# A change to a kernel

A Trainium2 kernel in raw Bass. Each change is traced through the code before it is run; then its result is given, and at the end why.

## The inputs

From the reference program:

~~~python
D_MODEL = 1024
BATCH = 1
SEQ = 1024
DEPTH = 2
GRID_W = 64
CTX_LEN = 256
Q_BLOCK = 128
ROPE_BASE = 10000.0
RMS_EPS = 1e-6
LN_EPS = 1e-5
MLA_HEADS = 8
MLA_Q_LORA = 384
MLA_KV_LORA = 256
MLA_NOPE = 64
MLA_ROPE = 32
MLA_V = 64
MLA_QK = MLA_NOPE + MLA_ROPE
MLA_SCALE = MLA_QK ** -0.5
HEAD_DIM = 64
GQA_HEADS = 8
GQA_KV_HEADS = 2
GQA_GROUP = GQA_HEADS // GQA_KV_HEADS
GQA_SCALE = HEAD_DIM ** -0.5
MIX_WIDTH = MLA_HEADS * MLA_V + GQA_HEADS * HEAD_DIM
IN_SPLITS = (MLA_Q_LORA,
             MLA_Q_LORA + MLA_KV_LORA,
             MLA_Q_LORA + MLA_KV_LORA + MLA_ROPE,
             MLA_Q_LORA + MLA_KV_LORA + MLA_ROPE + GQA_HEADS * HEAD_DIM,
             MLA_Q_LORA + MLA_KV_LORA + MLA_ROPE + (GQA_HEADS + GQA_KV_HEADS) * HEAD_DIM)
IN_COLS = MLA_Q_LORA + MLA_KV_LORA + MLA_ROPE + (GQA_HEADS + 2 * GQA_KV_HEADS) * HEAD_DIM
N_GROUPS = 4
EXPERTS_PER_GROUP = 8
N_EXPERTS = N_GROUPS * EXPERTS_PER_GROUP
TOP_K = 2
D_FF_EXPERT = 512
MOE_BLOCK = 128
def setup_inputs(seed: int = 0) -> dict:
    key = jax.random.key(seed)
    ks = jax.random.split(key, 26)
    f32 = jnp.float32
    L, D = DEPTH, D_MODEL
    def nrm(k, shape, scale):
        return jax.random.normal(k, shape, f32) * scale
    return {
        "x": nrm(ks[0], (BATCH, SEQ, D), 1.0),
        "c": nrm(ks[1], (BATCH, D), 1.0),
        "ctx": nrm(ks[2], (BATCH, CTX_LEN, D), 1.0),
        "c_ctx": nrm(ks[3], (D,), 1.0),
        "w_ada": nrm(ks[4], (L, D, 6 * D), D ** -0.5),
        "b_ada": nrm(ks[5], (L, 6 * D), 0.02),
        "w_in": nrm(ks[6], (L, D, IN_COLS), D ** -0.5),
        "g_q_a": 1.0 + nrm(ks[7], (L, MLA_Q_LORA), 0.02),
        "w_q_b": nrm(ks[8], (L, MLA_Q_LORA, MLA_HEADS * MLA_QK), MLA_Q_LORA ** -0.5),
        "g_kv_a": 1.0 + nrm(ks[9], (L, MLA_KV_LORA), 0.02),
        "w_kv_b": nrm(ks[10], (L, MLA_KV_LORA, MLA_HEADS * (MLA_NOPE + MLA_V)), MLA_KV_LORA ** -0.5),
        "g_gqa_q": 1.0 + nrm(ks[11], (L, HEAD_DIM), 0.02),
        "g_gqa_k": 1.0 + nrm(ks[12], (L, HEAD_DIM), 0.02),
        "w_o": nrm(ks[13], (L, MIX_WIDTH, D), MIX_WIDTH ** -0.5 * BETA),
        "ln1_g": 1.0 + nrm(ks[14], (L, D), 0.02),
        "ln1_b": nrm(ks[15], (L, D), 0.02),
        "w_router_grp": nrm(ks[16], (L, D, N_GROUPS), D ** -0.5),
        "b_router_grp": nrm(ks[17], (L, N_GROUPS), 0.01),
        "w_router_exp": nrm(ks[18], (L, D, N_EXPERTS), D ** -0.5),
        "b_router_exp": nrm(ks[19], (L, N_EXPERTS), 0.01),
        "w_gate": nrm(ks[20], (L, N_EXPERTS, D, D_FF_EXPERT), D ** -0.5),
        "w_up": nrm(ks[21], (L, N_EXPERTS, D, D_FF_EXPERT), D ** -0.5),
        "w_down": nrm(ks[22], (L, N_EXPERTS, D_FF_EXPERT, D), D_FF_EXPERT ** -0.5 * BETA),
        "ln2_g": 1.0 + nrm(ks[23], (L, D), 0.02),
        "ln2_b": nrm(ks[24], (L, D), 0.02),
    }
def setup_inputs(seed=0):
    import zlib
    import numpy as np
    out = dict(_drawn_inputs(seed))
    spreads = {}
    factors = {'ctx': 4.284,
     'g_q_a': 8.0,
     'g_kv_a': 8.0,
     'g_gqa_q': 8.0,
     'g_gqa_k': 8.0,
     'b_router_grp': 8.0,
     'b_router_exp': 6.266}
    for name, (base, spread) in spreads.items():
        noise = np.random.default_rng([zlib.crc32(name.encode()), seed]).standard_normal(out[name].shape)
        drawn = base * np.exp(spread * noise) if base else spread * noise
        out[name] = __import__('jax').numpy.asarray(drawn.astype(out[name].dtype))
    for name, factor in factors.items():
        out[name] = (out[name] * factor).astype(out[name].dtype)
    return out
~~~

## The kernel

This version passes the check below. Parts that the changes do not touch are left out, as marked.

~~~python
import numpy as np
import concourse.bass as bass
from concourse import mybir
from contextlib import ExitStack, contextmanager
F32 = mybir.dt.float32
I32 = mybir.dt.int32
F32R = mybir.dt.float32r
ALU = mybir.AluOpType
ACT = mybir.ActivationFunctionType
AX = mybir.AxisListType
P = 128
D = 1024
SEQ = 1024
CTX = 256
DEPTH = 2
KC = D // P
CT = CTX // P
LT = SEQ // P
NT = CT + LT
# ... lines 20 to 34 left out
NGRP, PER, NE, TOPK, FF = 4, 8, 32, 2, 512
# ... lines 36 to 41 left out
NB = n_blocks(NT)
NJ = NB + NB % 2 + 2
FAR = 1 << 20
class Chain:
    def __init__(self, eng, sem):
        self.eng, self.sem, self.base, self.n = eng, sem, 0, 0
    def start(self, base):
        self.base, self.n = base, 0
    def step(self, ins):
        ins.then_inc(self.sem, 1)
        self.n += 1
        return self.base + self.n
    def link(self, ins):
        self.eng.wait_ge(self.sem, self.step(ins) + 1)
# ... lines 56 to 66 left out
def projections(nc, A, S, C, layer):
# ... lines 68 to 70 left out
    with ExitStack() as cx:
        new_semaphore = cx.enter_context(semaphores(nc))
        def sb(name, shape, dt=F32):
            return cx.enter_context(nc.sbuf_tensor(f"{name}{layer}", shape, dt))
        def sem(name, start=1):
            return new_semaphore(f"{name}{layer}", start)
# ... lines 77 to 84 left out
        hT = sb("hT", [P, KC, P])
# ... lines 86 to 111 left out
        if first_layer:
# ... lines 113 to 119 left out
            ad_small, ad_bias, ad_clear, row_clear, silu_done = sem("ad_small"), sem("ad_bias", 0), sem("ad_clear"), sem("row_clear"), sem("silu_done")
            mod_turned, mod_taken, ad_stored = sem("mod_turned"), sem("mod_taken"), sem("ad_stored")
        w_loaded, x_loaded = sem("w_loaded"), sem("x_loaded")
        prep = sem("prep", 0)
        t_full, freed, hi_done = sem("t_full"), [sem("freed0"), sem("freed1")], sem("hi_done")
# ... lines 125 to 130 left out
        block = cx.enter_context(nc.Block())
# ... lines 132 to 140 left out
        def _(sp):
# ... lines 142 to 170 left out
        def _(pool):
# ... lines 172 to 213 left out
        def _(act):
# ... lines 215 to 307 left out
        def _(dve):
# ... lines 309 to 377 left out
            def ad_take(step):
# ... lines 379 to 381 left out
                row = ad_row[:, bass.ds(step, 1), :].rearrange("p a n -> p (a n)")
# ... lines 383 to 423 left out
        def _(pe):
            ident = C["ident"]
# ... lines 426 to 528 left out
def attention(nc, S, C, layer):
# ... lines 530 to 535 left out
        for half in range(2):
# ... lines 537 to 541 left out
    def place(u):
# ... lines 543 to 563 left out
    turns = list(early)
# ... lines 565 to 579 left out
    with ExitStack() as cx:
        new_semaphore = cx.enter_context(semaphores(nc))
        def sb(n, shape, dt=F32):
            return cx.enter_context(nc.sbuf_tensor(f"at_{n}{layer}", shape, dt))
        def sem(n):
            return new_semaphore(f"at_{n}{layer}", 0)
# ... lines 586 to 601 left out
        k_loaded, g_loaded, v_loaded = [sem(f"k_loaded{s}") for s in range(2)], sem("g_loaded"), sem("v_loaded")
# ... lines 603 to 607 left out
        block = cx.enter_context(nc.Block())
# ... lines 609 to 615 left out
        def _(sp):
# ... lines 617 to 675 left out
        def _(pe):
# ... lines 677 to 701 left out
            def turn(v):
# ... lines 703 to 706 left out
                nc.tensor.transpose(sc[0:2 * na, 1280:1408], nm[:, v % 3, 0:2 * na], C["ident"][:, :]).then_inc(nm_full, 1)
# ... lines 708 to 728 left out
            def values(u, k):
                pair, t0, na, kb, nq = place(u)
                j = AT[u] + k
                if j == 0:
                    pe.wait_ge(v_loaded, 16)
# ... lines 734 to 774 left out
        def _(act):
# ... lines 776 to 784 left out
            def take_values(u):
# ... lines 786 to 789 left out
                nc.scalar.activation(raw[:, u % 2, 0:nq], op[:, 0:nq], ACT.Copy).then_inc(op_taken, 1)
            def take_sums(u):
                nq = U[u][2] * P
                act.wait_ge(r_full, u + 1)
                nc.scalar.activation(den[:, u % 2, 0:nq], op[:, 0:nq], ACT.Copy).then_inc(den_taken, 1)
            def take_row(v):
# ... lines 796 to 800 left out
                nc.scalar.activation(nmT[0:2 * na, n % 2, :], sc[0:2 * na, 1280:1408], ACT.Copy).then_inc(nm_out, 1)
            ones = C["ones"][:, 0:1]
            for s in range(2):
                nc.scalar.activation(km[QK:QK + 1, s, 0].rearrange("p h n -> p (h n)"),
                                     ones[QK:QK + 1, :].to_broadcast([1, 2 * NT * P]), ACT.Copy).then_inc(ones_set, 1)
            nc.scalar.activation(kl[HD:HD + 1, :, :].rearrange("p h n -> p (h n)"),
                                 ones[HD:HD + 1, :].to_broadcast([1, H_KV * NT * P]), ACT.Copy).then_inc(ones_set, 1)
# ... lines 808 to 821 left out
        def _(dve):
            def maximum(v, s):
                kb = U[v][3]
                dve.wait_ge(a_full, A_NO[v, s] + 1)
                nc.vector.tensor_reduce(nm[:, v % 3, s:s + 1], score_bank(A_NO[v, s])[:, 0:kb * P], AX.X, ALU.max, negate=True).then_inc(max_done, 1)
            def accumulate(u, k):
# ... lines 828 to 838 left out
                nc.vector.tensor_tensor(out, before, pt[:, j % PT, :, 0:nq], ALU.add).then_inc(acc_done, 1)
# ... lines 840 to 863 left out
        def _(pool):
            for u in range(len(U)):
                nq = U[u][2] * P
                pool.wait_ge(inv_done, pieces_done(u))
                if u >= 2:
                    pool.wait_ge(o_stored[u % 2], 16 * (u // 2))
                nc.gpsimd.tensor_tensor(ot[:, u % 2, 0:U[u][2], :].rearrange("p a n -> p (a n)"), raw[:, u % 2, 0:nq],
                                        rinv[:, u % 2, 0:nq], ALU.mult).then_inc(ot_ready, 1)
# ... lines 872 to 880 left out
def pool_rstd(nc, pool, C, mv, veps, rstd, mv_ready, eps_done, rstd_ready, t):
    pool.wait_ge(mv_ready, t + 2)
    nc.gpsimd.tensor_tensor(veps[:, :], mv[:, 1:2], C["eps"][:, 15:16], ALU.add).then_inc(eps_done, 1)
    pool.wait_ge(eps_done, t + 2)
    nc.gpsimd.tensor_tensor(rstd[:, :], veps[:, :], C["mhalf"][:, 0:1], ALU.pow).then_inc(rstd_ready, 1)
def mix_and_route(nc, A, S, C, LG, layer, stream):
    first, end = (0, CT) if stream == 0 else (CT, NT)
    n_tiles = end - first
    NR = NGRP + NE
    name = f"{'ctx' if stream == 0 else 'lat'}{layer}"
    with ExitStack() as cx:
        new_semaphore = cx.enter_context(semaphores(nc))
        def sb(n, shape):
            return cx.enter_context(nc.sbuf_tensor(f"mr_{n}_{name}", shape, F32))
        def sem(n, start=1):
            return new_semaphore(f"mr_{n}_{name}", start)
        w_o = sb("w_o", [P, KC, D])
        w_r = sb("w_r", [P, KC, NR])
        b_r = sb("b_r", [P, NR])
        bc = sb("bc", [P, 5, D])
        ot = sb("ot", [P, KC, P])
        xt = sb("xt", [P, D])
        oT = sb("oT", [P, KC, P])
# ... lines 904 to 909 stand in the diff
        veps = sb("veps", [P, 1])
        rstd = sb("rstd", [P, 1])
        filler = sb("filler", [P, 1])
        tp = [cx.enter_context(nc.psum_tensor(f"mr_tp{b}_{name}", [P, 4, P], F32)) for b in range(2)]
        mp = cx.enter_context(nc.psum_tensor(f"mr_mp_{name}", [P, D], F32))
        rp = cx.enter_context(nc.psum_tensor(f"mr_rp_{name}", [P, 512], F32))
        w_loaded, v_loaded, o_loaded, x_loaded = sem("w_loaded"), sem("v_loaded", 0), sem("o_loaded"), sem("x_loaded")
# ... lines 917 to 920 left out
        x1_ready, h_ready, out_stored = sem("x1_ready"), sem("h_ready"), sem("out_stored")
        block = cx.enter_context(nc.Block())
        STEPS = 9
        def row(ap, t):
            return ap.rearrange("(t p) n -> t p n", p=P)[bass.ds(t + first, 1)].rearrange("a p n -> p (a n)")
        @block.sync
        def _(sp):
            def load(t):
                sp.dma_start(ot[:, :, :], S["o_s"][bass.ds(t + first, 1)].rearrange("a p c n -> p (a c) n")).then_inc(o_loaded, 16)
            load(0)
            sp.dma_start(w_o[:, :, :], A["w_o"][layer].rearrange("(a p) n -> p a n", p=P)).then_inc(w_loaded, 16)
            with sp.Fori(1, n_tiles) as t:
                sp.wait_ge(o_taken, t + 1)
                load(t)
        @block.gpsimd
        def _(pool):
            for n, part in enumerate((2, 3, 4)):
                c0 = layer * 6 * D + part * D
# ... lines 939 to 946 stand in the diff
                pool_rstd(nc, pool, C, mv, veps, rstd, mv_ready, eps_done, rstd_ready, t)
        @block.scalar
        def _(act):
            def take_o(t):
                act.wait_ge(o_loaded, 16 * (t + 1) + 1)
                act.wait_ge(mix_full, 2 * t + 1)
                nc.scalar.activation(oT[:, :, :], ot[:, :, :], ACT.Copy).then_inc(o_taken, 1)
            def take_h(t):
                act.wait_ge(t_full, 2 * t + 2)
                nc.scalar.activation(hT[:, 0:4, :], tp[0][:, :, :], ACT.Copy).then_inc(t_act, 1)
            def load_x(t):
# ... lines 958 to 961 left out
                act.dma_start(xt[:, :], src).then_inc(x_loaded, 16)
            def store(t):
                act.wait_ge(x1_ready, t + 2)
                act.dma_start(row(S["x_s"], t), x1[:, :]).then_inc(out_stored, 16)
                act.wait_ge(h_ready, t + 2)
                act.dma_start(row(S["h_s"], t), h[:, :]).then_inc(out_stored, 16)
# ... lines 968 to 979 left out
        def _(pe):
# ... lines 981 to 984 left out
                        ins = nc.tensor.transpose(tp[b][:, k, :], src[:, bass.ts(4 * b + k, P)], C["ident"][:, :])
# ... lines 986 to 995 left out
            def route(t, taken):
                pe.wait_ge(h_ready, t + 2)
# ... lines 998 to 1004 left out
            pe.wait_ge(v_loaded, 144)
# ... lines 1006 to 1012 left out
        def _(dve):
            ch = Chain(dve, steps)
            def take_h(t):
                dve.wait_ge(t_full, 2 * t + 3)
                nc.vector.tensor_copy(hT[:, 4:8, :], tp[1][:, :, :]).then_inc(t_dve, 1)
            def norm(t):
# ... lines 1019 to 1024 left out
                dve.wait_ge(x_loaded, 16 * (t + 1) + 1)
                ch.link(nc.vector.scalar_tensor_tensor(u[:, :], xt[:, :], ALPHA, u[:, :], ALU.mult, ALU.add))
                def rs(ins):
                    ins.then_inc(mv_ready, 1)
                    dve.wait_ge(mv_ready, t + 2)
                    dve.wait_ge(rstd_ready, t + 2)
                    dve.wait_ge(out_stored, 32 * t + 1)
# ... lines 1032 to 1040 stand in the diff
                                                b_r[:, :], ALU.add))
            dve.wait_ge(v_loaded, 144)
            ch.link(nc.vector.tensor_scalar(bc[:, 2, :], bc[:, 2, :], 1.0, None, ALU.add))
            norm(0)
            with dve.Fori(1, n_tiles) as t:
                take_h(t - 1)
# ... lines 1047 to 1052 left out
def routing(nc, S, C, R, layer):
    t0 = 0 if layer < DEPTH - 1 else CT
    nt = NT - t0
    nb = n_blocks(nt)
    MAXB = nt
    with ExitStack() as cx:
        new_semaphore = cx.enter_context(semaphores(nc))
        def sb(n, shape, dt=F32):
# ... lines 1061 to 1068 stand in the diff
        q = sb("q", [P, nt])
        pstar = sb("pstar", [P, nt])
        e2 = sb("e2", [P, nt])
        r = sb("r", [P, nt, PER])
        ex = sb("ex", [P, nt, NGRP])
        ohg = sb("ohg", [P, nt, NGRP])
# ... lines 1075 to 1079 left out
        big = sb("big", [P, NE * max(NE, nj)])
        nbk = sb("nbk", [P, NE])
        endb = sb("endb", [P, NE])
        start = sb("start", [P, NE])
        total = sb("total", [P, NE])
        pos = sb("pos", [P, nt, NE])
# ... lines 1086 to 1092 stand in the diff
        ids = cx.enter_context(nc.psum_tensor(f"rt_ids{layer}", [P, 512], F32))
        pp = cx.enter_context(nc.psum_tensor(f"rt_pp{layer}", [P, 512], F32))
        tt = cx.enter_context(nc.psum_tensor(f"rt_tt{layer}", [P, 512], F32))
        step, shifted, exps = sem("step"), sem("shifted"), sem("exps")
        cnt_ready, prefix_done = sem("cnt_ready"), sem("prefix_done")
        slots_ready, ids_done, tables = sem("slots_ready"), sem("ids_done"), sem("tables")
        block = cx.enter_context(nc.Block())
        LG = R["lg"][:, t0:NT, :]
        @block.sync
        def _(sp):
            for k, tile in T.items():
                sp.dma_start(tile[(slice(None),) * len(tile.shape)], C["dram"][k]).then_inc(tables, 16)
        @block.scalar
        def _(act):
            act.wait_ge(shifted, 2)
            nc.scalar.activation(ex[:, :, :], ex[:, :, :], ACT.Exp).then_inc(exps, 1)
            act.wait_ge(shifted, 3)
            nc.scalar.activation(e2[:, :], e2[:, :], ACT.Exp).then_inc(exps, 1)
        @block.tensor
        def _(pe):
            pe.wait_ge(cnt_ready, 2)
            for j in range(nt):
                for i in range(j):
                    nc.tensor.matmul(pp[:, j * NE:(j + 1) * NE], C["ones"][:, :], cnt[:, i, :], start=(i == 0), stop=False)
                nc.tensor.matmul(pp[:, j * NE:(j + 1) * NE], C["tri"][:, :], cnt[:, j, :], start=(j == 0), stop=True)
            for i in range(nt):
                ins = nc.tensor.matmul(tt[:, 0:NE], C["ones"][:, :], cnt[:, i, :], start=(i == 0), stop=(i == nt - 1))
            ins.then_inc(prefix_done, 1)
            pe.wait_ge(slots_ready, 2)
            for k in range(TOPK):
                for t in range(nt):
                    ins = nc.tensor.matmul(ids[:, 0:nj], at_slot[:, k, t, :], in_step[:, k, t, :],
                                           start=(k == 0 and t == 0), stop=(k == TOPK - 1 and t == nt - 1))
            ins.then_inc(ids_done, 1)
        @block.vector
        def _(dve):
# ... lines 1129 to 1140 left out
            dve.wait_ge(tables, 16 * len(T) + 1)
            ch.link(V.tensor_reduce(m[:, :], lg, AX.X, ALU.max))
            V.tensor_tensor(ex[:, :, :], lg, wide(m[:, :], NGRP), ALU.subtract).then_inc(shifted, 1)
# ... lines 1144 to 1150 left out
            V.tensor_tensor(e2[:, :], m2[:, :], m1[:, :], ALU.subtract).then_inc(shifted, 1)
# ... lines 1152 to 1156 left out
            V.tensor_tensor(cnt[:, :, :], e_of[0], e_of[1], ALU.add).then_inc(cnt_ready, 1)
# ... lines 1158 to 1172 left out
            ch.link(V.tensor_tensor(b3, nbk[:, :].unsqueeze(1).to_broadcast([P, NE, NE]), T["upto"][:, :, :], ALU.mult))
# ... lines 1174 to 1177 left out
                                    start[:, :].unsqueeze(1).to_broadcast([P, nt, NE]), ALU.add))
            for k in range(TOPK):
                ch.link(V.tensor_tensor(cnt[:, :, :], pos[:, :, :], e_of[k], ALU.mult))
                ch.link(V.tensor_reduce(dest[:, k, :], cnt[:, :, :], AX.X, ALU.add))
            ch.link(V.tensor_copy(desti[:, :, :], dest[:, :, :]))
            ch.link(V.tensor_single_scalar(desti[:, :, :], desti[:, :, :], P - 1, ALU.bitwise_and))
# ... lines 1184 to 1200 stand in the diff
            ch.link(V.tensor_scalar(nobody[:, :], ids[:, 0:nj], 0.0, float(FAR), ALU.is_equal, ALU.mult))
            ch.link(V.scalar_tensor_tensor(R["dst"][:, 0:nj], ids[:, 0:nj], -1.0, nobody[:, :], ALU.add, ALU.add))
            ch.link(V.tensor_single_scalar(R["src"][:, 0:nj], R["dst"][:, 0:nj], 1, ALU.arith_shift_right))
def experts(nc, A, S, C, R, layer):
    nb = n_blocks(NT if layer < DEPTH - 1 else LT)
    turns = (nb + 1) // 2
# ... lines 1207 to 1290 stand in the diff
                if k == 0:
                    pe.wait_ge(x_loaded[u], 16 * loads)
                for c in range(4):
                    ins = nc.tensor.transpose(tx[k][:, c, :], xb[:, u, bass.ts(4 * k + c, P)], C["ident"][:, :])
# ... lines 1295 to 1315 stand in the diff
                for u in range(2):
                    b = 2 * i + u
# ... lines 1318 to 1385 stand in the diff
            for p in range(4):
                low(0, 0, p)
            with dve.Fori(0, turns) as i:
# ... lines 1389 to 1402 stand in the diff
def combine(nc, A, S, C, R, layer, out):
    last = layer == DEPTH - 1
    t0 = CT if last else 0
    nt = NT - t0
    with ExitStack() as cx:
        new_semaphore = cx.enter_context(semaphores(nc))
        def sb(n, shape):
            return cx.enter_context(nc.sbuf_tensor(f"cb_{n}{layer}", shape, F32))
        def sem(n, start=1):
            return new_semaphore(f"cb_{n}{layer}", start)
        y = sb("y", [P, nt, TOPK, D])
        bc = sb("bc", [P, 4, D])
# ... lines 1415 to 1422 left out
        gathered, w_loaded, x_loaded = [sem(f"gathered{t}", 0) for t in range(nt)], sem("w_loaded"), sem("x_loaded")
        steps, mv_ready, eps_done, rstd_ready = sem("steps"), sem("mv_ready"), sem("eps_done"), sem("rstd_ready")
        x_used, x2_ready, out_stored = sem("x_used"), sem("x2_ready"), sem("out_stored")
        block = cx.enter_context(nc.Block())
        STEPS = 7
        @block.gpsimd
        def _(pool):
            for t in range(nt):
                pool_rstd(nc, pool, C, mv, veps, rstd, mv_ready, eps_done, rstd_ready, t)
        @block.sync
        def _(sp):
            c0 = layer * 6 * D + 5 * D
            ys = S["y_s"].rearrange("(t p k) n -> t p k n", p=P, k=TOPK)
            sp.dma_start(y[:, 0], ys[t0]).then_inc(gathered[0], 16)
            sp.dma_start(bc[:, 0, :], S["ada"][0, c0:c0 + D].partition_broadcast(P)).then_inc(w_loaded, 16)
            sp.dma_start(bc[:, 1, :], S["ada"][1, c0:c0 + D].partition_broadcast(P)).then_inc(w_loaded, 16)
            sp.dma_start(bc[:, 2, :], A["ln2_g"][layer].partition_broadcast(P)).then_inc(w_loaded, 16)
            sp.dma_start(bc[:, 3, :], A["ln2_b"][layer].partition_broadcast(P)).then_inc(w_loaded, 16)
            xs = S["x_s"].rearrange("(t p) n -> t p n", p=P)
            dst = (out[0] if last else S["x_s"]).rearrange("(t p) n -> t p n", p=P)
            for t in range(1, nt):
                sp.dma_start(y[:, t], ys[t + t0]).then_inc(gathered[t], 16)
            with sp.Fori(0, nt) as t:
                sp.wait_ge(x_used, t + 1)
                sp.dma_start(xt[:, :], xs[bass.ds(t + t0, 1)].rearrange("a p n -> p (a n)")).then_inc(x_loaded, 16)
                sp.wait_ge(x2_ready, t + 2)
                sp.dma_start(dst[bass.ds(t, 1)].rearrange("a p n -> p (a n)"), x2[:, :]).then_inc(out_stored, 16)
            sp.wait_ge(out_stored, 16 * nt + 1)
        @block.vector
        def _(dve):
            ch = Chain(dve, steps)
            dve.wait_ge(w_loaded, 65)
            for gate, first, n in ((0, 0, CT), (1, CT, LT)):
                if last and gate == 0:
                    continue
                done = 0 if last else first
                for i in range(n):
                    t = i + done
                    dve.wait_ge(gathered[t], 16)
                    ch.start((i + done) * STEPS)
                    dve.wait_ge(x2_ready, t + 1)
                    w = [R["wt"][:, k, bass.ds(t, 1)] for k in range(TOPK)]
                    ya, yc = (y[:, t, k, :] for k in range(TOPK))
                    ch.link(nc.vector.tensor_scalar(u[:, :], ya, w[0], None, ALU.mult))
                    ch.link(nc.vector.scalar_tensor_tensor(u[:, :], yc, w[1], u[:, :], ALU.mult, ALU.add))
                    ch.link(nc.vector.tensor_tensor(u[:, :], u[:, :], bc[:, gate, :], ALU.mult))
                    dve.wait_ge(x_loaded, 16 * (t + 1) + 1)
                    nc.vector.scalar_tensor_tensor(u[:, :], xt[:, :], ALPHA, u[:, :], ALU.mult, ALU.add).then_inc(x_used, 1)
                    dve.wait_ge(x_used, t + 2)
                    def rs(ins):
                        ins.then_inc(mv_ready, 1)
                        dve.wait_ge(mv_ready, t + 2)
                        dve.wait_ge(rstd_ready, t + 2)
                        dve.wait_ge(out_stored, 16 * t + 1)
                        return rstd[:, 0:1]
                    norm_steps(nc, dve, ch, u, stats, mv, rs, bc[:, 2, :], bc[:, 3, :], x2[:, :], filler[:, :]).then_inc(x2_ready, 1)
                    assert ch.n == STEPS
CONSTS = ("ident", "tri", "ones", "mhalf", "eps")
def backbone(nc, A, consts, out, stop=None):
    S = {}
    def dram(name, shape):
# ... lines 1484 to 1493 left out
    dram("y_s", [NT * P * TOPK, D])
    with ExitStack() as cx:
        C = {k: cx.enter_context(nc.sbuf_tensor(f"c_{k}", list(consts[k].shape), F32)) for k in CONSTS}
        C["dram"] = consts
        R = {"lg": cx.enter_context(nc.sbuf_tensor("logits", [P, NT, NGRP + NE], F32)),
# ... lines 1499 to 1504 stand in the diff
            @block.sync
            def _(sp):
                for k in CONSTS:
                    n = len(consts[k].shape)
                    at = (slice(None),) * n
                    sp.dma_start(C[k][at], consts[k]).then_inc(loaded, 16)
                sp.wait_ge(loaded, 16 * len(CONSTS))
        for layer in range(DEPTH):
# ... lines 1513 to 1534 left out
def constants():
# ... lines 1536 to 1539 left out
    c["eps"] = np.full((P, 16), RMS_EPS, f)
    c["eps"][:, 15] = LN_EPS
    def all_rows(v):
        return np.ascontiguousarray(np.broadcast_to(np.asarray(v, f), (P,) + np.shape(v)))
    c["rev"] = all_rows(np.arange(PER, 0, -1))
# ... lines 1545 to 1550 stand in the diff
    e = np.arange(NE)
    c["upto"] = all_rows(e[:, None] >= e[None, :])
    pos = np.arange(SEQ)
    rc = np.stack([pos // GRID_W, pos % GRID_W]).astype(f)
    for name, dim in (("rope_mla", ROPE), ("rope_gqa", HD)):
        half = dim // 2
# ... lines 1557 to 1567 left out
def kernel(**inputs):
# ... lines 1569 to 1571 left out
    arrays, A, consts = {}, {}, {}
    for name in _INS:
        a = np.ascontiguousarray(inputs[name])
        arrays[f"in_{name}"] = a
        A[name] = nc.dram_tensor(f"in_{name}", a.shape, mybir.dt.from_np(a.dtype), kind="ExternalInput").ap()
    for name, a in constants().items():
        arrays[f"const_{name}"] = a
        consts[name] = nc.dram_tensor(f"const_{name}", a.shape, F32, kind="ExternalInput").ap()
# ... lines 1580 to 1583 left out
~~~

## The check

Each version is built for the chip and then run in the instruction-level simulator with its race detector on. The run must end, and the outputs must be finite and agree with the reference within bounds. A version can fail by a data race, a semaphore race, a deadlock, NaN or inf, wrong values, a read of memory that it has not written, or a refusal by the build. The simulator fills memory that was never written with NaN and refuses most reads of bytes that still belong to an earlier tile.

## Change 1, to the kernel above

~~~diff
--- before.py
+++ after.py
@@ -904,6 +904,7 @@
         u = sb("u", [P, D])
         x1 = sb("x1", [P, D])
         h = sb("h", [P, D])
+        hs = sb("hs", [P, D])
         hT = sb("hT", [P, KC, P])
         stats = sb("stats", [P, 2, 6])
         mv = sb("mv", [P, 2])
@@ -939,8 +940,8 @@
                 pool.dma_start(bc[:, n, :], S["ada"][stream, c0:c0 + D].partition_broadcast(P)).then_inc(v_loaded, 16)
             pool.dma_start(bc[:, 3, :], A["ln1_g"][layer].partition_broadcast(P)).then_inc(v_loaded, 16)
             pool.dma_start(bc[:, 4, :], A["ln1_b"][layer].partition_broadcast(P)).then_inc(v_loaded, 16)
-            pool.dma_start(w_r[:, :, 0:NGRP], A["w_router_grp"][layer].rearrange("(a p) n -> p a n", p=P)).then_inc(v_loaded, 16)
-            pool.dma_start(w_r[:, :, NGRP:NR], A["w_router_exp"][layer].rearrange("(a p) n -> p a n", p=P)).then_inc(v_loaded, 16)
+            pool.dma_start(w_r[:, :, 0:NGRP], A["w_router_grp"][layer].rearrange("(p a) n -> p a n", a=KC)).then_inc(v_loaded, 16)
+            pool.dma_start(w_r[:, :, NGRP:NR], A["w_router_exp"][layer].rearrange("(p a) n -> p a n", a=KC)).then_inc(v_loaded, 16)
             pool.dma_start(b_r[:, 0:NGRP], A["b_router_grp"][layer].partition_broadcast(P)).then_inc(v_loaded, 16)
             pool.dma_start(b_r[:, NGRP:NR], A["b_router_exp"][layer].partition_broadcast(P)).then_inc(v_loaded, 16)
             with pool.Fori(0, n_tiles) as t:
@@ -1032,9 +1033,10 @@
                     return rstd[:, 0:1]
                 norm_steps(nc, dve, ch, u, stats, mv, rs, bc[:, 3, :], bc[:, 4, :], x1[:, :], filler[:, :]).then_inc(x1_ready, 1)
                 dve.wait_ge(x1_ready, t + 2)
-                ch.link(nc.vector.tensor_tensor(h[:, :], x1[:, :], bc[:, 2, :], ALU.mult))
+                ch.link(nc.vector.tensor_tensor(hs[:, :], x1[:, :], bc[:, 2, :], ALU.mult))
                 assert ch.n == STEPS - 1
-                nc.vector.tensor_tensor(h[:, :], h[:, :], bc[:, 1, :], ALU.add).then_inc(h_ready, 1)
+                nc.vector.tensor_tensor(h[:, :].rearrange("p (a q) -> p q a", a=KC), hs[:, :].rearrange("p (q a) -> p q a", a=KC),
+                                        bc[:, 1, :].rearrange("p (q a) -> p q a", a=KC), ALU.add).then_inc(h_ready, 1)
             def logits(t):
                 dve.wait_ge(r_full, t + 2)
                 ch.step(nc.vector.tensor_tensor(LG[:, bass.ds(t + first, 1), :].rearrange("p a n -> p (a n)"), rp[:, 0:NR],
@@ -1061,8 +1063,8 @@
             return cx.enter_context(nc.sbuf_tensor(f"rt_{n}{layer}", shape, dt))
         def sem(n, start=1):
             return new_semaphore(f"rt_{n}{layer}", start)
-        T = {k: sb(f"t_{k}", list(C["dram"][k].shape)) for k in ("rev", "edges", "upto", "step_no", "slot", "row")}
-        nj = nb + 3
+        T = {k: sb(f"t_{k}", list(C["dram"][k].shape)) for k in ("rev", "edges", "upto", "odd", "half", "step_no", "slot", "place", "row")}
+        nj = nb + nb % 2 + 2
         m = sb("m", [P, nt])
         m1 = sb("m1", [P, nt])
         m2 = sb("m2", [P, nt])
@@ -1086,7 +1088,10 @@
         dest = sb("dest", [P, TOPK, nt])
         desti = sb("desti", [P, TOPK, nt], I32)
         off = sb("off", [P, TOPK, nt])
+        steps_half = sb("steps_half", [P, 1])
+        first = sb("first", [P, nj])
         expert = sb("expert", [P, nj])
+        again = sb("again", [P, nj])
         at_slot = sb("at_slot", [P, TOPK, nt, P])
         in_step = sb("in_step", [P, TOPK, nt, nj])
         nobody = sb("nobody", [P, nj])
@@ -1184,17 +1189,29 @@
             ch.link(V.tensor_copy(off[:, :, :], desti[:, :, :]))
             ch.link(V.tensor_tensor(dest[:, :, :], dest[:, :, :], off[:, :, :], ALU.subtract))
             filled = endb[:, NE - 1:NE]
+            ch.link(V.tensor_tensor(again[:, :], T["step_no"][:, 0:nj], filled.to_broadcast([P, nj]), ALU.is_lt))
+            b2 = again[:, :].rearrange("p (j s) -> p s j", s=2)[:, 0, :]
+            ch.link(V.tensor_reduce(steps_half[:, :], b2, AX.X, ALU.add))
+            ch.link(V.scalar_tensor_tensor(first[:, :], T["odd"][:, 0:nj], steps_half[:, 0:1], T["half"][:, 0:nj], ALU.mult, ALU.add))
+            ch.link(V.tensor_tensor(again[:, :], T["step_no"][:, 0:nj], filled.to_broadcast([P, nj]), ALU.is_ge))
+            ch.link(V.scalar_tensor_tensor(first[:, :], again[:, :], float(FAR), first[:, :], ALU.mult, ALU.add))
             V.tensor_tensor(at_slot[:, :, :, :], off[:, :, :].unsqueeze(3).to_broadcast([P, TOPK, nt, P]),
                             T["slot"][:, :].unsqueeze(1).unsqueeze(1).to_broadcast([P, TOPK, nt, P]), ALU.is_equal)
             ch.link(V.tensor_tensor(in_step[:, :, :, :], dest[:, :, :].unsqueeze(3).to_broadcast([P, TOPK, nt, nj]),
-                                    T["step_no"][:, 0:nj].unsqueeze(1).unsqueeze(1).to_broadcast([P, TOPK, nt, nj]), ALU.is_equal))
+                                    first[:, :].unsqueeze(1).unsqueeze(1).to_broadcast([P, TOPK, nt, nj]), ALU.is_equal))
             V.tensor_tensor(in_step[:, :, :, :], in_step[:, :, :, :],
                             T["row"][:, :, t0:NT].unsqueeze(3).to_broadcast([P, TOPK, nt, nj]), ALU.mult).then_inc(slots_ready, 1)
             b3 = big[:, 0:NE * nj].rearrange("p (b e) -> p b e", e=NE)
             ch.link(V.tensor_tensor(b3, endb[:, :].unsqueeze(1).to_broadcast([P, nj, NE]),
-                                    T["step_no"][:, 0:nj].unsqueeze(2).to_broadcast([P, nj, NE]), ALU.is_le))
+                                    first[:, :].unsqueeze(2).to_broadcast([P, nj, NE]), ALU.is_le))
             ch.link(V.tensor_reduce(expert[:, :], b3, AX.X, ALU.add))
-            ch.link(V.tensor_scalar(expert[:, :], expert[:, :], float(NE - 1), None, ALU.min))
+            ch.link(V.tensor_scalar(expert[:, :], expert[:, :], float(NE - 1), float(layer * NE), ALU.min, ALU.add))
+            ch.link(V.tensor_tensor(nobody[:, 2:nj], expert[:, 2:nj], expert[:, 0:nj - 2], ALU.is_equal))
+            ch.link(V.tensor_tensor(again[:, 2:nj], again[:, 2:nj], nobody[:, 2:nj], ALU.add))
+            ch.link(V.tensor_scalar(again[:, :], again[:, :], float(FAR), None, ALU.mult))
+            ch.link(V.scalar_tensor_tensor(again[:, :], expert[:, :], float(2 * P), again[:, :], ALU.mult, ALU.add))
+            for k in range(2):
+                ch.step(V.tensor_scalar(R["wi"][:, k, 0:nj], again[:, :], T["place"][:, k:k + 1], None, ALU.add))
             ch.step(V.tensor_scalar(R["blk"][:, 0:1], filled, 1.0 / P, None, ALU.mult))
             ch.step(V.tensor_copy(R["blk"][:, 1:nj + 1], expert[:, :]))
             dve.wait_ge(ids_done, 2)
@@ -1207,84 +1224,80 @@
     FC = FF // P
     PK = 4
     LO0 = 5
+    PIECES, USES = 6, 5
     with ExitStack() as cx:
         new_semaphore = cx.enter_context(semaphores(nc))
         def sb(n, shape, dt=F32):
             return cx.enter_context(nc.sbuf_tensor(f"ex_{n}{layer}", shape, dt))
         def sem(n, start=1):
             return new_semaphore(f"ex_{n}{layer}", start)
-        wr = sb("wr", [P, 2, 4, PK, FF])
+        wr = sb("wr", [P, 2, PIECES, PK, FF])
         wh = sb("wh", [P, 4, PK, FF], F32R)
         wl = sb("wl", [P, 4, PK, FF], F32R)
-        wd = sb("wd", [P, 2, FC, D])
         xb = sb("xb", [P, 2, D])
         xh = sb("xh", [P, KC, P], F32R)
         xl = sb("xl", [P, KC, P], F32R)
         sg = sb("sg", [P, FF])
-        hm = sb("hm", [P, FF])
-        hT = sb("hT", [P, FC, P])
+        hm = sb("hm", [P, FC, P])
+        hh = sb("hh", [P, FC, P], F32R)
+        hl = sb("hl", [P, FC, P], F32R)
         y = sb("y", [P, 2, D])
         tx = [cx.enter_context(nc.psum_tensor(f"ex_tx{b}_{layer}", [P, 4, P], F32)) for b in range(2)]
         th = [cx.enter_context(nc.psum_tensor(f"ex_th{b}_{layer}", [P, 4, P], F32)) for b in range(2)]
         gp = cx.enter_context(nc.psum_tensor(f"ex_gp{layer}", [P, FF], F32))
         vp = cx.enter_context(nc.psum_tensor(f"ex_vp{layer}", [P, FF], F32))
         yp = cx.enter_context(nc.psum_tensor(f"ex_yp{layer}", [P, D], F32))
-        raw_full = [[sem(f"raw_full{u}{p}") for p in range(4)] for u in range(2)]
-        d_loaded = [sem(f"d_loaded{u}") for u in range(2)]
+        raw_full = [[sem(f"raw_full{u}{p}", 0) for p in range(PIECES)] for u in range(2)]
         x_loaded = [sem(f"x_loaded{u}", 0) for u in range(2)]
         hi_done, lo_done, piece_used = sem("hi_done"), sem("lo_done", LO0), sem("piece_used")
         x_turned, xh_done, xl_done = sem("x_turned"), sem("xh_done"), sem("xl_done")
-        silu_done, hm_ready, h_turned, hT_ready = sem("silu_done"), sem("hm_ready"), sem("h_turned"), sem("hT_ready")
-        y_full, y_out, y_stored, y_left = sem("y_full", 3), sem("y_out", 2), sem("y_stored", 0), sem("y_left", 2)
+        silu_done, hm_ready, h_turned, hh_done, hl_done = sem("silu_done"), sem("hm_ready"), sem("h_turned"), sem("hh_done"), sem("hl_done")
+        y_full, y_out, y_left = sem("y_full"), sem("y_out", 2), sem("y_left", 2)
+        y_stored = [sem(f"y_stored{u}", 0) for u in range(2)]
         x_cleared = sem("x_cleared")
         block = cx.enter_context(nc.Block())
         def filled(eng):
             return eng.value_load(R["blk"][0:1, 0:1], min_val=1, max_val=nb)
-        @block.sync
-        def _(sp):
-            def expert_of(b):
-                return sp.value_load(R["blk"][0:1, bass.ds(b + 1, 1)], min_val=0, max_val=NE - 1)
-            def piece(e, u, p):
-                w = A["w_gate" if p < 2 else "w_up"][layer][bass.ds(e, 1)].rearrange("e (a p) n -> p (e a) n", p=P)
-                sp.dma_start(wr[:, u, p], w[:, (p % 2) * PK:(p % 2 + 1) * PK, :]).then_inc(raw_full[u][p], 16)
-            n = filled(sp)
-            e = expert_of(0)
-            for p in range(4):
-                piece(e, 0, p)
-            with sp.Fori(0, turns) as i:
-                for u in range(2):
-                    b = 2 * i + u
-                    with sp.If(b < n):
-                        e = expert_of(b)
-                        sp.wait_ge(y_full, 2 * b + 1)
-                        sp.dma_start(wd[:, u], A["w_down"][layer][bass.ds(e, 1)].rearrange("e (a p) n -> p (e a) n", p=P)).then_inc(d_loaded[u], 16)
-                        e = expert_of(b + 1)
-                        for p in range(4):
-                            sp.wait_ge(lo_done, 4 * b + p + LO0 - 3)
-                            piece(e, 1 - u, p)
         @block.gpsimd
         def _(pool):
             def rows_in(u, b):
                 pool.indirect_dma_start(xb[:, u, :], None, S["h_s"][:, :], bass.IndirectOffsetOnAxis(R["src"][:, b:b + 1], 0),
                                         bounds_check=NT * P - 1, oob_is_err=False).then_inc(x_loaded[u], 16)
+            def piece(u, b, p):
+                w = A["w_gate" if p < 2 else "w_up" if p < 4 else "w_down"]
+                w = w.rearrange("l e (r a) n -> (l e r) (a n)", r=2 * P)
+                pool.indirect_dma_start(wr[:, u, p].rearrange("p a n -> p (a n)"), None, w,
+                                        bass.IndirectOffsetOnAxis(R["wi"][:, p % 2, b:b + 1], 0),
+                                        bounds_check=DEPTH * NE * 2 * P - 1, oob_is_err=False).then_inc(raw_full[u][p], 16)
             n = filled(pool)
             nc.gpsimd.memset(xb[:, :, :], 0.0).then_inc(x_cleared, 1)
             pool.wait_ge(x_cleared, 2)
             for u in range(2):
                 rows_in(u, u)
-            pool.wait_ge(x_turned, 3)
-            rows_in(0, 2)
+                for p in range(PIECES):
+                    piece(u, u, p)
             for b in range(nb):
                 u = b % 2
                 with pool.If(b < n):
+                    pool.wait_ge(x_turned, 2 * b + 3)
+                    rows_in(u, b + 2)
+                    for p in range(PIECES):
+                        pool.wait_ge(lo_done, PIECES * b + p + LO0 + 1)
+                        piece(u, b + 2, p)
                     pool.wait_ge(y_out, 2 * b + 4)
                     pool.indirect_dma_start(S["y_s"][:, :], bass.IndirectOffsetOnAxis(R["dst"][:, b:b + 1], 0), y[:, u, :], None,
-                                            bounds_check=TOPK * NT * P - 1, oob_is_err=False).then_inc(y_stored, 16)
-                    pool.wait_ge(x_turned, 2 * b + 5)
-                    rows_in(1 - u, b + 3)
-                    pool.wait_ge(y_stored, 16 * (b + 1))
-                    pool.wait_ge(x_loaded[1 - u], 16 * (b // 2 + 2 + u))
-                    pool.sem_inc(y_left, 1)
+                                            bounds_check=TOPK * NT * P - 1, oob_is_err=False).then_inc(y_stored[u], 16)
+        @block.sync
+        def _(sp):
+            n = filled(sp)
+            for b in range(nb):
+                u = b % 2
+                with sp.If(b < n):
+                    for p in range(PIECES):
+                        sp.wait_ge(raw_full[u][p], 16 * (b // 2 + 2))
+                    sp.wait_ge(x_loaded[u], 16 * (b // 2 + 2))
+                    sp.wait_ge(y_stored[u], 16 * (b // 2 + 1))
+                    sp.sem_inc(y_left, 1)
         @block.tensor
         def _(pe):
             def turn_x(u, loads, k):
@@ -1295,21 +1308,42 @@
                 ins.then_inc(x_turned, 1)
             def turn_h(b, k):
                 pe.wait_ge(hm_ready, 2 * b + k + 2)
-                for c in range(2):
-                    ins = nc.tensor.transpose(th[k][:, c, :], hm[:, bass.ts(2 * k + c, P)], C["ident"][:, :])
+                for c in range(2 * k, 2 * k + 2):
+                    ins = nc.tensor.transpose(th[k][:, c % 2, :], hm[:, c, :], C["ident"][:, :])
                 ins.then_inc(h_turned, 1)
-            def product(out, b, p0):
+            def product(out, b, u, p0):
                 for k in range(KC):
                     p, j = p0 + k // PK, k % PK
+                    q = (2 * u + p) % 4
                     if j == 0:
-                        pe.wait_ge(lo_done, 4 * b + p + 1 + LO0)
-                    nc.tensor.matmul(out[:, :], xh[:, k, :], wh[:, p, j, :], start=(k == 0), stop=False)
-                    nc.tensor.matmul(out[:, :], xh[:, k, :], wl[:, p, j, :], start=False, stop=False)
-                    ins = nc.tensor.matmul(out[:, :], xl[:, k, :], wh[:, p, j, :], start=False, stop=(k == KC - 1))
+                        pe.wait_ge(lo_done, PIECES * b + p + 1 + LO0)
+                    nc.tensor.matmul(out[:, :], xh[:, k, :], wh[:, q, j, :], start=(k == 0), stop=False)
+                    nc.tensor.matmul(out[:, :], xh[:, k, :], wl[:, q, j, :], start=False, stop=False)
+                    ins = nc.tensor.matmul(out[:, :], xl[:, k, :], wh[:, q, j, :], start=False, stop=(k == KC - 1))
                     if j == PK - 1:
                         ins.then_inc(piece_used, 1)
+            def down(b, u, k):
+                q = (2 * u + 4 + k) % 4
+                pe.wait_ge(lo_done, PIECES * b + 4 + k + 1 + LO0)
+                pe.wait_ge(hh_done, 2 * b + k + 2)
+                W = [w[:, q].rearrange("p a n -> p (a n)").rearrange("p (c n) -> p c n", c=2) for w in (wh, wl)]
+                for m in range(2):
+                    if k == 0:
+                        pe.wait_ge(y_out, 2 * b + m + 1)
+                    out = yp[:, m * 512:(m + 1) * 512]
+                    cols = slice(m * 512, (m + 1) * 512)
+                    for c in range(2):
+                        nc.tensor.matmul(out, hh[:, 2 * k + c, :], W[0][:, c, cols], start=(k == 0 and c == 0), stop=False)
+                        nc.tensor.matmul(out, hh[:, 2 * k + c, :], W[1][:, c, cols], start=False, stop=False)
+                    if m == 0:
+                        pe.wait_ge(hl_done, 2 * b + k + 2)
+                    for c in range(2):
+                        ins = nc.tensor.matmul(out, hl[:, 2 * k + c, :], W[0][:, c, cols], start=False, stop=(k == 1 and c == 1))
+                    if k == 1:
+                        ins.then_inc(y_full, 1)
+                    elif m == 1:
+                        ins.then_inc(piece_used, 1)
             n = filled(pe)
-            pe.wait_ge(y_left, 2)
             turn_x(0, 1, 0)
             turn_x(0, 1, 1)
             with pe.Fori(0, turns) as i:
@@ -1318,68 +1352,73 @@
                     with pe.If(b < n):
                         pe.wait_ge(xl_done, 2 * b + 3)
                         pe.wait_ge(silu_done, b + 1)
-                        product(gp, b, 0)
+                        product(gp, b, u, 0)
                         pe.wait_ge(hm_ready, 2 * b + 1)
-                        product(vp, b, 2)
+                        product(vp, b, u, 2)
                         turn_x(1 - u, i + 1 + u, 0)
                         turn_h(b, 0)
                         turn_x(1 - u, i + 1 + u, 1)
                         turn_h(b, 1)
-                        pe.wait_ge(d_loaded[u], 16 * (i + 1) + 1)
-                        for m in range(2):
-                            pe.wait_ge(y_out, 2 * b + m + 1)
-                            for c in range(FC):
-                                if m == 0 and c % 2 == 0:
-                                    pe.wait_ge(hT_ready, 2 * b + c // 2 + 2)
-                                ins = nc.tensor.matmul(yp[:, m * 512:(m + 1) * 512], hT[:, c, :], wd[:, u, c, m * 512:(m + 1) * 512],
-                                                       start=(c == 0), stop=(c == FC - 1))
-                            ins.then_inc(y_full, 1)
+                        down(b, u, 0)
+                        down(b, u, 1)
         @block.scalar
         def _(act):
             def take_x(b, k):
                 act.wait_ge(x_turned, 2 * b + k + 2)
                 nc.scalar.activation(xh[:, 4 * k:4 * k + 4, :], tx[k][:, :, :], ACT.Copy).then_inc(xh_done, 1)
-            def high(u, loads, used, p):
-                act.wait_ge(raw_full[u][p], 16 * loads + 1)
+            def high(u, p, loads, used):
+                q = (2 * u + p) % 4
+                act.wait_ge(raw_full[u][p], 16 * loads)
                 if used is not None:
-                    act.wait_ge(piece_used, used + p)
-                nc.scalar.activation(wh[:, p], wr[:, u, p], ACT.Copy).then_inc(hi_done, 1)
+                    act.wait_ge(piece_used, used)
+                nc.scalar.activation(wh[:, q], wr[:, u, p], ACT.Copy).then_inc(hi_done, 1)
             def take_h(b, k):
                 act.wait_ge(h_turned, 2 * b + k + 2)
-                nc.scalar.activation(hT[:, 2 * k:2 * k + 2, :], th[k][:, 0:2, :], ACT.Copy).then_inc(hT_ready, 1)
+                nc.scalar.activation(hh[:, 2 * k:2 * k + 2, :], th[k][:, 0:2, :], ACT.Copy).then_inc(hh_done, 1)
+            def out(b, u, m):
+                act.wait_ge(y_full, 2 * b + m + 2)
+                nc.scalar.activation(y[:, u, m * 512:(m + 1) * 512], yp[:, m * 512:(m + 1) * 512], ACT.Copy).then_inc(y_out, 1)
             n = filled(act)
             take_x(0, 0)
             take_x(0, 1)
             for p in range(4):
-                high(0, 1, None, p)
+                high(0, p, 1, None)
             with act.Fori(0, turns) as i:
                 for u in range(2):
                     b = 2 * i + u
                     with act.If(b < n):
-                        act.wait_ge(piece_used, 4 * b + 3)
+                        used = USES * b + 2
+                        high(u, 4, i + 1, used)
+                        act.wait_ge(piece_used, used + 1)
                         act.wait_ge(hm_ready, 2 * b + 1)
                         nc.scalar.activation(sg[:, :], gp[:, :], ACT.Silu).then_inc(silu_done, 1)
-                        high(1 - u, i + 1 + u, 4 * b + 2, 0)
-                        high(1 - u, i + 1 + u, 4 * b + 2, 1)
+                        high(u, 5, i + 1, used + 1)
+                        high(1 - u, 0, i + 1 + u, used + 2)
                         take_x(b + 1, 0)
                         take_h(b, 0)
                         take_x(b + 1, 1)
                         take_h(b, 1)
-                        high(1 - u, i + 1 + u, 4 * b + 2, 2)
-                        high(1 - u, i + 1 + u, 4 * b + 2, 3)
+                        high(1 - u, 1, i + 1 + u, used + 3)
+                        high(1 - u, 2, i + 1 + u, used + 4)
                         act.wait_ge(y_left, b + 1)
-                        for m in range(2):
-                            act.wait_ge(y_full, 2 * b + m + 4)
-                            nc.scalar.activation(y[:, u, m * 512:(m + 1) * 512], yp[:, m * 512:(m + 1) * 512], ACT.Copy).then_inc(y_out, 1)
+                        out(b, u, 0)
+                        act.wait_ge(y_full, 2 * b + 3)
+                        high(1 - u, 3, i + 1 + u, None)
+                        out(b, u, 1)
         @block.vector
         def _(dve):
             def rest_x(b, k):
                 dve.wait_ge(xh_done, 2 * b + k + 2)
                 nc.vector.tensor_tensor(xl[:, 4 * k:4 * k + 4, :], tx[k][:, :, :], xh[:, 4 * k:4 * k + 4, :].bitcast(F32),
                                         ALU.subtract).then_inc(xl_done, 1)
+            def rest_h(b, k):
+                dve.wait_ge(hh_done, 2 * b + k + 2)
+                nc.vector.tensor_tensor(hl[:, 2 * k:2 * k + 2, :], th[k][:, 0:2, :], hh[:, 2 * k:2 * k + 2, :].bitcast(F32),
+                                        ALU.subtract).then_inc(hl_done, 1)
             def low(b, u, p):
-                dve.wait_ge(hi_done, 4 * b + p + 2)
-                nc.vector.tensor_tensor(wl[:, p], wr[:, u, p], wh[:, p].bitcast(F32), ALU.subtract).then_inc(lo_done, 1)
+                q = (2 * u + p) % 4
+                dve.wait_ge(hi_done, PIECES * b + p + 2)
+                nc.vector.tensor_tensor(wl[:, q], wr[:, u, p], wh[:, q].bitcast(F32), ALU.subtract).then_inc(lo_done, 1)
             n = filled(dve)
             rest_x(0, 0)
             rest_x(0, 1)
@@ -1389,14 +1428,18 @@
                 for u in range(2):
                     b = 2 * i + u
                     with dve.If(b < n):
-                        low(b + 1, 1 - u, 0)
-                        dve.wait_ge(piece_used, 4 * b + 5)
+                        low(b, u, 4)
+                        low(b, u, 5)
+                        dve.wait_ge(piece_used, USES * b + 5)
                         dve.wait_ge(silu_done, b + 2)
                         for k in range(2):
-                            half = slice(k * 2 * P, (k + 1) * 2 * P)
-                            nc.vector.tensor_tensor(hm[:, half], sg[:, half], vp[:, half], ALU.mult).then_inc(hm_ready, 1)
+                            S2, V2 = (t[:, :].rearrange("p (q c) -> p c q", c=FC)[:, 2 * k:2 * k + 2, :] for t in (sg, vp))
+                            nc.vector.tensor_tensor(hm[:, 2 * k:2 * k + 2, :], S2, V2, ALU.mult).then_inc(hm_ready, 1)
                         rest_x(b + 1, 0)
+                        rest_h(b, 0)
                         rest_x(b + 1, 1)
+                        rest_h(b, 1)
+                        low(b + 1, 1 - u, 0)
                         low(b + 1, 1 - u, 1)
                         low(b + 1, 1 - u, 2)
                         low(b + 1, 1 - u, 3)
@@ -1499,6 +1542,7 @@
              "wt": cx.enter_context(nc.sbuf_tensor("weights", [P, TOPK, NT], F32)),
              "src": cx.enter_context(nc.sbuf_tensor("row_from", [P, NJ], I32)),
              "dst": cx.enter_context(nc.sbuf_tensor("row_to", [P, NJ], I32)),
+             "wi": cx.enter_context(nc.sbuf_tensor("piece_of", [P, 2, NJ], I32)),
              "blk": cx.enter_context(nc.sbuf_tensor("blocks", [P, NJ + 1], I32))}
         loaded = cx.enter_context(nc.semaphore("consts_loaded"))
         with nc.Block() as block:
@@ -1545,6 +1589,9 @@
     c["edges"] = all_rows(P * np.arange(NT))
     step = np.arange(NJ)
     c["step_no"] = all_rows(P * step)
+    c["odd"] = all_rows(P * (step % 2))
+    c["half"] = all_rows(P * (step // 2))
+    c["place"] = (2 * i[:, None] + np.arange(2)).astype(f)
     c["slot"] = all_rows(i)
     tok = P * np.arange(NT) + i[:, None]
     c["row"] = (TOPK * tok[:, None, :] + np.arange(TOPK)[:, None] + 1).astype(f)
~~~

### Trace

1. Hunks, in order.
 - `mix_and_route`: new tile `hs`; `w_r` is loaded as `(p a) n`; `h` is written through a permuting view.
 - `routing`: `nj` is now `nb + nb % 2 + 2`; tables `odd`, `half`, `place`; tiles `steps_half`, `first`, `again`; a new step order; `R["wi"]` is written.
 - `experts`: `wr` has 6 pieces per parity and `wd` is gone; `hm`, `hh`, `hl` replace `hm`, `hT`; weights are gathered by Pool; SP only counts `y_left`; PE, ACT and DVE use a ring of four `wh`/`wl` slots; `y_stored` is split by parity.
 - `backbone` and `constants`: `wi`, `odd`, `half`, `place`.

2. Permutation in `h`. The output view is `"p (a q) -> p q a"` and the input views are `"p (q a) -> p q a"`, so column 128a+q of `h` holds feature 8q+a. A transposed chunk k puts feature 8q+k on partition q. `w_r` with `(p a)` puts feature 8p+a at [p, a]. The router sum therefore pairs equal features. `hs` is written under `ch.link` before the add, and the chain still counts `STEPS - 1`. The next tile's write of `hs` follows the `out_stored` wait, which follows `h_ready`, so the earlier read has finished.

3. Step order. `b2` takes the even columns of `again`, and `nj = nb + nb % 2 + 2` is even, as the split needs. `steps_half` is ceil(n/2). For n=5: even steps 0, 2, 4 give blocks 0, 1, 2; odd steps 1, 3 give 3, 4. Every block appears once. Step 5 has `again`=1, so `first` gains FAR and no `in_step` entry matches. Each dependent write of `again` and `first` is linked.

4. Are the skipped weights right? `again` is 1 past the end, plus 1 when `expert[j]` equals `expert[j-2]`. Columns 0 and 1 of `nobody` are not read there. The index is expert·256 + 2i + k + again·2^20; with `layer*NE` added, the largest good value is 63·256+255 = 16383, the stated bound. All values stay below 2^24, hence exact. A skipped load leaves the same expert's piece in the same parity buffer. Steps 0 and 1 are always loaded, since at least 2048 assignments give at least 16 blocks. Thus `wr` is never read unwritten.

5. Weight rows. For gate and up, a=4: row 2i+k holds features 8i+4k..8i+4k+3, so slot j of piece k is chunk 4k+j, matching `xb`'s permuted columns. For `w_down`, a=2: row 2i+k holds features 4i+2k and 4i+2k+1. `hm` is taken as `"p (q c) -> p c q"`, feature 4q+c, and `down` pairs `hh[:, 2 * k + c, :]` with `W[0][:, c, cols]`. The features agree.

6. Space. Expert tiles: 98304 (`wr`) + 65536 (`wh`, `wl`) + 8192 (`xb`) + 8192 (`xh`, `xl`) + 2048 + 3·2048 + 8192 (`y`) = 196608 bytes. Against about 208 KiB usable this leaves about 16 KiB for constants and `R`; the visible ones are a few KiB. PSUM stays at eight banks.

7. Slots and counts. q = (2u+p)%4 equals (6b+p)%4. ACT's order is pieces 0 to 3 of block 0, then (b,4), (b,5), (b+1,0..3), so `hi_done` for (b,p) is 6b+p+2, as DVE waits. `lo_done` starts at 5 and reaches 6b+p+6, as PE and Pool wait. `piece_used` starts at 1 and gains 5 per block. Reuse of (b,0) by (b,4) needs 5b+2 = `used`; (b,5) needs `used`+1; (b+1,0), (b+1,1), (b+1,2) need `used`+2, +3, +4, the last from `down` k=0. Does (b+1,3) wait for piece (b,5)? Yes: `act.wait_ge(y_full, 2 * b + 3)`, the increment of m=1, k=1, the piece's last reader. For b=0 the waits are 2, 3, 4, 5, 6 and y_full 3.

8. Cycles between engines. PE runs gp, vp, turn_x 0, turn_h 0, turn_x 1, turn_h 1, down 0, down 1. ACT runs high 4, silu, high 5, next 0, take_x and take_h alternately, next 1 and 2, out 0, next 3, out 1. DVE runs low 4 and 5, hm, rest_x and rest_h alternately, then the next lows. High 4 needs only the first half of gp; low 5 needs gp complete; hm needs vp; `down` needs `hl_done`, which DVE gives before the next lows. `y_out` 2b+m+1 is met by the previous block's outputs. No cycle appears. At the last block n-1, block n's rows and pieces were issued by Pool at b=n-2, so the look-ahead is supplied.

9. `y_left`. It starts at 2; ACT waits b+1, meaning SP finished block b-2. SP there waits loads of block b, already permitted by `lo_done` of b-2, and the store of b-2, issued after `y_out`. For b=2 the value 3 comes after block 0. This also guards `y[:, u]`.

10. PSUM overlaps and buffers. `rest_h` reads `th[k]` after `hh_done`, so ACT has left that bank. PE rewrites `th` only after waiting both `hl_done` halves of the previous block. The two halves of `yp` are separate banks, each with one `start`; the Trainium skill's PSUM page says `first_mm` clears the bank containing its output, so neither half disturbs the other. `hm` reads only one PSUM input. `hh` is rewritten after `h_turned`, and matmuls complete in order by the TensorE page.

11. DMA reuse. `piece(u, b + 2, p)` waits for `lo_done` of (b,p), after both readers of `wr`. `rows_in(u, b + 2)` waits `x_turned` 2b+3, both halves turned. Each `raw_full` and `x_loaded` has one load in flight, so no partial counts mix. SP's waits cover loads to n+1 and every store before the block ends.

12. Are two stores into `y_s` ordered? Previously Pool waited `y_stored` before the next store; now stores b and b+1 can be in flight together, since for block b+1 `y_left` reaches only b-1. Their destinations come from `R["dst"]`, one row per assignment, and empty rows lie beyond the bound. Blocks do not share rows by step 3, so the bytes are disjoint. How the detector takes the extent of an indirect store is not printed.

13. Precision of `down`. It now uses three split products, dropping only the low-by-low term, as gate and up do. The error should stay small.

14. No certain fault was found. The riskiest access is the pair of overlapping indirect stores, closed by distinct rows from `first` and `dest`; next is the `wh` slot of piece 5, closed by the `y_full` wait. The forecast is that the version passes, with a data race as the chief alternative.

Verdict before the run: it passes the check (chance of passing: 78 in 100).

### Result

The version passed the check. It also gave the right result on a Trainium2 chip.

## Why change 1 passed

A near version failed with a semaphore race:

~~~text
SemaphoreRace: SP (I-9002) waits for semaphore $128 ex_y_stored0 >= 16, which can be met by Pool (I-7180) (incremented it to 16) and also by Pool (I-7216) (incremented it to 32): on hardware the wait may pass after either.
~~~

From that version to this one:

~~~diff
--- before.py
+++ after.py
@@ -1253,5 +1253,6 @@
         x_turned, xh_done, xl_done = sem("x_turned"), sem("xh_done"), sem("xl_done")
         silu_done, hm_ready, h_turned, hh_done, hl_done = sem("silu_done"), sem("hm_ready"), sem("h_turned"), sem("hh_done"), sem("hl_done")
-        y_full, y_out, y_stored, y_left = sem("y_full"), sem("y_out", 2), sem("y_stored", 0), sem("y_left", 2)
+        y_full, y_out, y_left = sem("y_full"), sem("y_out", 2), sem("y_left", 2)
+        y_stored = [sem(f"y_stored{u}", 0) for u in range(2)]
         x_cleared = sem("x_cleared")
         block = cx.enter_context(nc.Block())
@@ -1286,5 +1287,5 @@
                     pool.wait_ge(y_out, 2 * b + 4)
                     pool.indirect_dma_start(S["y_s"][:, :], bass.IndirectOffsetOnAxis(R["dst"][:, b:b + 1], 0), y[:, u, :], None,
-                                            bounds_check=TOPK * NT * P - 1, oob_is_err=False).then_inc(y_stored, 16)
+                                            bounds_check=TOPK * NT * P - 1, oob_is_err=False).then_inc(y_stored[u], 16)
         @block.sync
         def _(sp):
@@ -1296,5 +1297,5 @@
                         sp.wait_ge(raw_full[u][p], 16 * (b // 2 + 2))
                     sp.wait_ge(x_loaded[u], 16 * (b // 2 + 2))
-                    sp.wait_ge(y_stored, 16 * (b + 1))
+                    sp.wait_ge(y_stored[u], 16 * (b // 2 + 1))
                     sp.sem_inc(y_left, 1)
         @block.tensor
~~~

The weakest place is the completion count of the scatters into `S["y_s"]`. Pool no longer waits for one store before issuing the next. Store b+1 needs `pool.wait_ge(y_out, 2 * b + 4)` for its own block. ACT produces that after `act.wait_ge(y_left, b + 1)`, which for block b+1 means SP has finished only block b-1. Stores b and b+1 can therefore be in flight together.

In the near version both raised one `y_stored`, and SP waited `16 * (b + 1)`. Block 1's outputs need `y_left` at 2, its start value, so nothing put store 1 after SP's wait for store 0 or after store 0's completion. The message says this: `ex_y_stored0 >= 16` can be met by I-7180 (to 16) or I-7216 (to 32). They are likely stores 0 and 1.

Now `.then_inc(y_stored[u], 16)` leaves only stores of one parity on each semaphore, so the next one there after store b is store b+2. Store 2 needs `y_out` 8. ACT reaches it only after `y_left` 3, which SP raises after `sp.wait_ge(y_stored[u], 16 * (b // 2 + 1))` for block 0. So each semaphore has one store in flight.

The message reports the ambiguous wait, and the Trainium skill's DMA page gives the rule: one semaphore per in-flight slot, because another transfer's increments can fill the count.

The trace in hindsight. The forecast was right. Step 9 decided it: "SP finished block b-2" recounts correctly (2 plus b-1 increments gives b+1), and this is what puts store b+2 after SP's wait for store b. Step 11 asked whether partial counts mix only for `raw_full` and `x_loaded`. Step 12 found the overlapping stores but tested only their rows, so the reason for splitting `y_stored` was never stated. The result settles for the checker step 12's doubt over the extent of indirect stores, which rested on unprinted detector behaviour. Step 13's small error was an estimate; the pass and the right chip result bear it out. Step 6's room for constants rested partly on left-out lines.

To carry over. When a wait between DMAs on one queue is removed so that two can be in flight, check for every wait on a semaphore they raise that each increment it does not count is ordered after the wait or after the increments it counts, following the wait chain from the counting engine back to the next issue.
